# A change to a kernel

A Trainium2 kernel in Tile. Each change is traced through the code before it is run; then its result is given, and at the end why.

## The inputs

From the reference program:

~~~python
D_MODEL = 1024
BATCH = 1
SEQ = 256
DEPTH = 2
CONV_W = D_MODEL // 4
CONV_WIDTH = 31
DIFF_HEADS = 4
DIFF_HD = D_MODEL // 16
DIFF_VD = 2 * DIFF_HD
DN_HEADS = 4
DN_HD = D_MODEL // 16
DN_CONV = 5
DN_CHUNK = 64
Q_BLOCK = 128
ROPE_THETA = 10000.0
MIX_WIDTH = CONV_W + DIFF_HEADS * DIFF_VD + DN_HEADS * DN_HD
D_FF = 11 * D_MODEL // 4
N_EXPERTS = 8
TOP_K = 2
D_FF_EXPERT = 7 * D_MODEL // 2
N_DENSE = (DEPTH + 1) // 2
N_MOE = DEPTH // 2
DEEPNORM_ALPHA = (2 * DEPTH) ** 0.25
DEEPNORM_BETA = (8 * DEPTH) ** -0.25
LN_EPS = 1e-5
PROJ_SIZES = (2 * CONV_W,
              DIFF_HEADS * 2 * DIFF_HD,
              DIFF_HEADS * 2 * DIFF_HD,
              DIFF_HEADS * DIFF_VD,
              3 * DN_HEADS * DN_HD,
              DN_HEADS * DN_HD,
              2 * DN_HEADS,
              2 * DN_HEADS)
PROJ_DIM = sum(PROJ_SIZES)
DEPTH_2 = 1
GRID_W = 64
N_HEADS = 8
N_KV_HEADS = 2
HEAD_DIM = 64
GQA_GROUP = N_HEADS // N_KV_HEADS
LRU_BLOCKS = 8
LRU_C = 8.0
def setup_inputs(seed=0):
    out = dict(first_inputs(seed))
    for name, value in second_inputs(seed + 1).items():
        if name != "x":
            out[name + "_2"] = value
    return out
def setup_inputs(seed=0):
    import zlib
    import numpy as np
    out = dict(_drawn_inputs(seed))
    spreads = {}
    factors = {'conv_dw_b': 2.954,
     'conv_ln_g': 5.244,
     'conv_ln_b': 4.141,
     'diff_subln_g': 4.656,
     'dn_norm_g': 8.0,
     'norm1_g_2': 3.325,
     'q_norm_g_2': 25.804,
     'k_norm_g_2': 29.026,
     'ba_f_2': 64.0,
     'bx_f_2': 33.913,
     'ba_b_2': 64.0,
     'bx_b_2': 46.804,
     'norm2_g_2': 14.404,
     'up_conv_b_2': 29.499,
     'final_g_2': 7.941,
     'lru_conv_b_2': 7.78}
    for name, (base, spread) in spreads.items():
        noise = np.random.default_rng([zlib.crc32(name.encode()), seed]).standard_normal(out[name].shape)
        drawn = base * np.exp(spread * noise) if base else spread * noise
        out[name] = __import__('jax').numpy.asarray(drawn.astype(out[name].dtype))
    for name, factor in factors.items():
        out[name] = (out[name] * factor).astype(out[name].dtype)
    return out
~~~

## The kernel

This version passes the check below. Parts that the changes do not touch are left out, as marked.

~~~python
import math
from contextlib import ExitStack, nullcontext
import numpy as np
import concourse.bass as bass
import concourse.tile as tile
from concourse import mybir
from concourse._compat import with_exitstack
F32 = mybir.dt.float32
F32R = mybir.dt.float32r
I32 = mybir.dt.int32
AF = mybir.ActivationFunctionType
OP = mybir.AluOpType
AX = mybir.AxisListType
PSUM = bass.MemoryType.PSUM
S = 256
D = 1024
P = 128
ORDER = ("ddggddddcaadacgadadaacdadd", "ddggdcddddaagadaacaacdddad")
PATS = (("G", "G", "", "G", "VVG", "VG"), ("VG", "", "G", "G", "VG", "G"))
TAPS = 2
STEPS = "R mb E B3 RT ET bk kd qd szg rot0 rot1 vv pT qdT wT qkT Q2 oc".split()
ENGS = ("VVVGGVGVGGAAAAAAAAA", "VGVVVVVGGGAAAAAAVVA")
HOLD = (2, 2)
HOLD0 = 4
WARM = (6, 4, 14, 0)
WARM0 = 38
ORDER2 = "lllqqqqlqyylllqq"
PATS2 = ("VG", "G", "VG", "VG", "VVG")
WIDE = 192
FOLLOW = ((0, 1, 0, 1, 0, 1, 0), (1, 0, 1, 0, 1, 0, 1), (2, 3, 2, 3, 2, 3, 2), (1, 0, 1, 0, 1, 0, 1))
MORE = 3
KT = D // P
ALPHA = 4.0 ** 0.25
LN_EPS = 1e-5
UNIT = 4 * 272
CONST_COLS = {}
# ... lines 37 to 40 left out
    same = half[:, None] == half[None, :]
    m = np.arange(64)
    out = []
    def put(name, a):
        a = np.asarray(a, np.float32).reshape(P, -1)
        CONST_COLS[name] = (sum(x.shape[1] for x in out), a.shape[1])
        out.append(a)
# ... lines 48 to 84 left out
CONSTS = constants()
class K:
    def __init__(self, tc, ctx, a):
        self.tc, self.ctx, self.a = tc, ctx, a
        self.nc = tc.nc
        self.V, self.A, self.G, self.T = self.nc.vector, self.nc.scalar, self.nc.gpsimd, self.nc.tensor
        self.const = self.pool("const", 1)
        self.wp = self.pool("wp", 1)
        self.xp = self.pool("xp", 1)
        self.ps = ctx.enter_context(tc.tile_pool(name="ps", bufs=1, space=PSUM))
# ... lines 95 to 99 left out
        self.half_neg = self.const.tile([P, 1], F32, name="half_neg")
        self.G.memset(self.half_neg, -0.5)
        self.zero = self.const.tile([P, P], F32R, name="zero")
# ... lines 103 to 105 left out
    def pool(self, name, bufs):
        return self.ctx.enter_context(self.tc.tile_pool(name=name, bufs=bufs))
    def consts(self, pool, a, b, eng=None):
        self.n += 1
        t = pool.tile([P, b - a], F32, name=f"cst{a}_{self.n}")
        (eng or self.A).dma_start(t, self.a["cst"][:, a:b])
        self.cst.append((a, b, t))
    def c(self, name, pat=None, **kw):
        o, n = CONST_COLS[name]
        a, b, t = [x for x in self.cst if x[0] <= o < x[1]][-1]
        ap = t[:, o - a:o - a + n]
        return ap.rearrange(pat, **kw) if pat else ap
    def bank(self, tag="mm", bufs=None):
        self.n += 1
        bufs = bufs or 4
        return self.ps.tile([P, 512], F32, tag=tag, name=f"{tag}{self.n}", bufs=bufs)
    def load(self, ap, n=4096):
        src = self.raws[self.chunk % len(self.raws)]
        self.chunk += 1
        raw = src[0].tile([P, 4096], F32, tag="raw", name=f"raw{self.chunk}", bufs=src[1]) if isinstance(src, tuple) else src
        self.nc.sync.dma_start(raw[:, :n], ap)
        return raw
    def split(self, src, shape, H=None, L=None, eng=None):
        self.n += 1
        hold = None
        if H is None:
            a, b = shape
            if self.hold:
                eng, hold = self.hold.pop(0)
            H = self.wp.tile([P, UNIT], F32R, tag="wH", name=f"wH{self.n}", bufs=4)[:, :a * b].rearrange(
                "p (a b) -> p a b", a=a)
            L = self.wp.tile([P, UNIT], F32R, tag="wL", name=f"wL{self.n}", bufs=4)[:, :a * b].rearrange(
                "p (a b) -> p a b", a=a)
        self.A.copy(H, src)
        with self.tc.issue_after(hold.ins) if hold else nullcontext():
            (eng or self.V).tensor_tensor(L, src, H.bitcast(F32), OP.subtract)
        return H, L
    def mm3(self, out, lh, ll, rh, rl, start, stop):
        self.T.matmul(out, lhsT=lh, rhs=rh, start=start, stop=False)
        self.T.matmul(out, lhsT=lh, rhs=rl, start=False, stop=False)
        return self.T.matmul(out, lhsT=ll, rhs=rh, start=False, stop=stop)
    def transpose(self, out, in_):
        n = in_.shape[0]
        self.tlast = self.T.transpose(out, in_, self.c("ident")[:n, :n])
    def rsqrt(self, out, src, scale, eps):
        self.V.tensor_scalar(out, src, scale, eps, op0=OP.mult, op1=OP.add)
        n = out.shape[1]
        return self.G.tensor_tensor(out, out, self.half_neg.to_broadcast([P, n]), OP.pow)
    def to_T(self, xn, HT, LT, width=D, t=None, tag="mm"):
        m = min(4, width // P)
        if t is None:
            for t in range(2):
                self.to_T(xn[:, t], HT, LT, width, t, tag)
        else:
            for k in range(0, width // P, m):
# ... lines 161 to 164 left out
                o = (slice(None), slice(k, k + m), slice(t * P, (t + 1) * P))
                ca = self.A.copy(HT[o], v)
                last = self.V.tensor_tensor(LT[o], v, HT[o].bitcast(F32), OP.subtract)
            return last, ca
    def xT_tiles(self, name):
        return (self.xp.tile([P, KT, S], F32R, tag="xTH", name=name + "H", bufs=1),
                self.xp.tile([P, KT, S], F32R, tag="xTL", name=name + "L", bufs=1))
    def load_x(self, xT, xH, xL):
        for i in range(2):
            ks = slice(i * 4, i * 4 + 4)
            xf = self.load(xT[:, i * 1024:i * 1024 + 1024], 1024)[:, 0:1024].rearrange("p (k s) -> p k s", k=4)
            self.split(xf, None, xH[:, ks], xL[:, ks])
    def unit_eng(self, pat):
        self.un = getattr(self, "un", -1) + 1
        return self.G if pat and pat[self.un % len(pat)] == "G" else self.V
    def step(self, name):
        return {"V": self.V, "G": self.G, "A": self.A}[ENGS[self.layer][STEPS.index(name)]]
    def copy(self, name, out, in_):
        e = self.step(name)
        (e.copy if e is self.A else e.tensor_copy)(out, in_)
    def scale(self, name, out, in_, by):
        e = self.step(name)
        e.mul(out, in_, by) if e is self.A else e.tensor_scalar(out, in_, by, None, op0=OP.mult)
    def proj_T2(self, b, src, xH, xL, pat=None):
        for j in range(2):
            H, L = self.split(src[:, :, j * P:j * P + P], (KT, P), eng=self.unit_eng(pat))
            for k in range(KT):
                last = self.mm3(b[:, j * 256:j * 256 + 256], H[:, k], L[:, k], xH[:, k, :], xL[:, k, :], k == 0,
                                k == KT - 1)
        return last
    def proj_nat(self, outs, src, m, xH, xL, k0=0, first=0, last=KT - 1, pat=None):
        n, N = src.shape[1:]
        for j0 in range(0, n, m):
            H, L = self.split(src[:, j0:j0 + m], (m, N), eng=self.unit_eng(pat))
            for j in range(m):
                k = k0 + j0 + j
                for t in range(2):
                    xs = slice(t * P, (t + 1) * P)
                    self.mm3(outs[t], xH[:, k, xs], xL[:, k, xs], H[:, j], L[:, j], k == first, k == last)
    def layer_norm(self, r, t, g, b, add=None):
        V = self.V
# ... lines 206 to 219 left out
    def row(self, ap, tag="row", bufs=1):
        self.n += 1
        r = self.mp.tile([P, D], F32, tag=tag, name=f"row{self.n}", bufs=bufs)
        self.A.dma_start(r, ap.partition_broadcast(P))
        return r
    def add_norm(self, xn, t, acc, g, b):
        def add(n, r):
            self.V.scalar_tensor_tensor(r, r, ALPHA, acc[n], op0=OP.mult, op1=OP.add)
        return self.layer_norm(xn, t, g, b, add)
    def rms(self, xn, t, g, dst, add=None):
# ... lines 230 to 242 left out
    def warm(self, n, after=None):
        b = self.bank()
        z = self.zero[:, None, :].to_broadcast([P, 4, P])
        with self.tc.issue_after(after.ins) if after else nullcontext():
            for i in range(n):
                last = self.T.matmul(b.rearrange("p (a b) -> p a b", a=4), lhsT=self.zero, rhs=z, start=i == 0, stop=i == n - 1)
        return last
    def finish(self, xn, p, mm, HT, LT, after=None):
        if WARM[0]:
            self.warm(WARM[0], mm)
        for t in range(2):
            last, self.last = self.to_T(xn[:, t], HT, LT, t=t)
            if after:
                after(t)
            if t == 0 and mm and WARM[1]:
                self.warm(WARM[1], self.tlast)
        self.hold = [(self.G, p)] * HOLD[0] + [(self.V, last)] * HOLD[1]
    def softplus(self, x, out, tag):
        V = self.V
        ax, ex, z2 = (self.sm(list(x.shape), tag + c, 1) for c in "abc")
        V.scalar_tensor_tensor(ax, x, -1.0, x, op0=OP.mult, op1=OP.max)
        self.A.activation(ex, ax, AF.Exp, scale=-1.0)
        V.tensor_scalar(ax, ex, 2.0, None, op0=OP.add)
# ... lines 266 to 271 left out
        V.scalar_tensor_tensor(out, out, 1.0, ex, op0=OP.add, op1=OP.mult)
        V.tensor_scalar(ax, x, 0.0, None, op0=OP.max)
        V.scalar_tensor_tensor(out, out, 2.0, ax, op0=OP.mult, op1=OP.add)
    def sm(self, shape, tag, bufs=4):
        self.n += 1
        return self.mp.tile(shape, F32, tag="sm_" + tag, name=f"sm_{tag}{self.n}", bufs=bufs)
    def wk(self, cols, tag, bufs):
        self.n += 1
        return self.mp.tile([P, cols], F32, tag=tag, name=f"{tag}{self.n}", bufs=bufs)
    def mixer(self, layer, xn, xH, xL, after):
        V, A, G, T, a = self.V, self.A, self.G, self.T, self.a
# ... lines 283 to 285 left out
        def part(o, cols):
            r = self.load(w_in[P * o:P * (o + KT * cols)].rearrange("(p n) -> p n", p=P), KT * cols)
            return r[:, 0:KT * cols].rearrange("p (k f) -> p k f", k=KT)
# ... lines 289 to 294 left out
        pp = self.mp.tile([P, 98 + 512], F32, tag="pp", name=f"pp{layer}")
        dma(pp, a["mix_p"][layer])
        rows = self.mp.tile([P, 464], F32, tag="rows", name=f"rows{layer}")
# ... lines 298 to 302 left out
        else:
            rw = self.sm([P, KT, 8], "rw", 1)
            dma(rw, a["router"])
            self.rr = self.xp.tile([P, KT, 16], F32R, name="rr")
            A.copy(self.rr[:, :, 0:8], rw)
            G.tensor_tensor(self.rr[:, :, 8:16], rw, self.rr[:, :, 0:8].bitcast(F32), OP.subtract)
        def kz():
            kb = self.bank("acc")
            self.proj_T2(kb, rk, xH, xL)
            zb = [self.bank("acc"), self.bank("acc")]
            self.proj_nat([z[:, :272] for z in zb], rz, 4, xH, xL)
            return kb, zb
        def qv(i):
            b = self.bank()
            self.proj_T2(b, rqv[:, :, i * 256:i * 256 + 256], xH, xL, pat=PATS[layer][0])
            return b
# ... lines 319 to 325 left out
        held = None
        for g in ORDER[layer]:
            if g == "c" and held is not None:
                with self.tc.issue_after(held.ins):
                    next(gens[g], None)
            else:
                r = next(gens[g], None)
                if g == "a" and r is not None:
                    held = r
        for g in gens:
            assert next(gens[g], 0) == 0, g
        acc = [[self.bank("acc") for n in range(2)] for t in range(2)]
        wos = [self.load(a["w_o"][layer, n])[:, :4096].rearrange("p (k f) -> p k f", k=KT) for n in range(2)]
        for u in range(2):
            for n in range(2):
                self.proj_nat([acc[0][n], acc[1][n]], wos[n][:, u * 2:u * 2 + 2], 2, yH, yL, u * 2, pat=PATS[layer][5])
        HL = [(n, u * 2, self.split(wos[n][:, u * 2:u * 2 + 2], (2, 512), eng=self.unit_eng(PATS[layer][5])))
              for n in range(2) for u in (2, 3)]
        after = after()
        for t in range(2):
            ts = slice(t * P, (t + 1) * P)
            for n, k0, (H, L) in HL:
                for j in range(2):
                    k = k0 + j
                    mm = self.mm3(acc[t][n], yH[:, k, ts], yL[:, k, ts], H[:, j], L[:, j], False, k == KT - 1)
            after(t, acc[t], mm, yH, yL)
        return yH, yL
    def after_mixer(self, layer, xn):
        g, b = self.row(self.a["ln"][layer, 0], "s5"), self.row(self.a["ln"][layer, 1], "s2")
        def after(t, acc, mm, yH, yL):
            p = self.add_norm(xn, t, acc, g, b)
            if t == 1:
                self.finish(xn, p, mm, yH, yL, (lambda t: self.logits(t, yH, yL)) if layer == 1 else None)
        return after
    def gates(self, rows, shared):
        V, A, G, T = self.V, self.A, self.G, self.T
# ... lines 362 to 364 left out
        for t in range(2):
            V.tensor_copy(gb[:, t], zb[t][:, 256:272])
        dth = lambda ap: ap.rearrange("p d (t h) -> p d t h", t=2)
        beta, beth, xa, pz, g = (self.sm([P, 2, 8], t, 1) for t in ("beta", "beth", "xa", "pz", "g"))
        A.activation(dth(beth), gb[:, :, 0:8].rearrange("p t (d h) -> p d t h", d=2), AF.Tanh, scale=0.5)
        nega = self.sm([P, 8], "nega", 1)
        A.activation(nega, a_log, AF.Exp)
# ... lines 372 to 377 left out
        V.tensor_scalar(beta, beth, 1.0, 0.5, op0=OP.add, op1=OP.mult)
        V.tensor_scalar(beth, beta, 0.5, None, op0=OP.mult)
# ... lines 380 to 388 left out
        G.tensor_scalar(ng, norm_g, 0.5, None, op0=OP.mult)
        th = self.wk(512, "t512", 4)
        for t in range(2):
            ts = slice(t * 256, t * 256 + 256)
            A.activation(th[:, ts], zb[t][:, 0:256], AF.Tanh, scale=0.5)
            V.scalar_tensor_tensor(sz[:, ts], th[:, ts], 1.0, zb[t][:, 0:256], op0=OP.add, op1=OP.mult)
        r3 = sz.rearrange("p (r d) -> p r d", d=64)
        self.step("szg").tensor_tensor(r3, r3, ng[:, None, :].to_broadcast([P, 8, 64]), OP.mult)
        shared["sz"] = sz
    def spread(self, dst, eng, vec, mask):
        eng.tensor_tensor(dst.rearrange("p (d r m) -> p d r m", d=2, m=64),
                          vec[:, :, :, None].to_broadcast([P, 2, 8, 64]),
                          self.c(mask, "p (d m) -> p d m", d=2)[:, :, None, :].to_broadcast([P, 2, 8, 64]), OP.mult)
    def decay(self, dst, src, bd):
        bd = self.c(bd, "p (d c) -> p d c", d=2)
        for d in range(2):
            b = self.bank("acc")
            self.T.matmul(b, lhsT=bd[:, d], rhs=src[:, d * 512:d * 512 + 512], start=True, stop=True)
            self.A.activation(dst[:, d * 512:d * 512 + 512], b, AF.Exp)
    def deltanet(self, kz, qv, pp, rows, yH, yL, shared):
        V, A, G, T = self.V, self.A, self.G, self.T
# ... lines 410 to 413 left out
        def short(i, src):
            for j in range(2):
                sr, dst, jj = src[:, j * 256:j * 256 + 256], cq[:, i, j], 2 * i + j
                A.activation(dst, sr, AF.Copy, scale=cw[:, jj * 5 + 2:jj * 5 + 3])
                for tap in (0, 1, 3, 4):
                    off = tap - 2
                    lo, hi = max(0, -off), S - max(0, off)
                    V.scalar_tensor_tensor(dst[:, lo:hi], sr[:, lo + off:hi + off], cw[:, jj * 5 + tap:jj * 5 + tap + 1],
                                           dst[:, lo:hi], op0=OP.mult, op1=OP.add)
            th = self.wk(512, "t512", 4).rearrange("p (j s) -> p j s", j=2)
            A.activation(th, cq[:, i], AF.Tanh, scale=0.5)
            V.scalar_tensor_tensor(cq[:, i], th, 1.0, cq[:, i], op0=OP.add, op1=OP.mult)
        def natural(i):
            b = self.bank("acc")
            for t in range(2):
                for j in range(2):
                    self.transpose(b[:, t * 256 + j * P:t * 256 + j * P + P], cq[:, i, j, t * P:(t + 1) * P])
            return b
        qkn = self.slot("qkn").rearrange("p (i n) -> p i n", i=2)
        def unit(i, scale):
            b = natural(i)
            sq = self.wk(512, "t512", 4)
# ... lines 436 to 484 left out
        W = self.wk(512, "t512", 4)[:, 0:256].rearrange("p (i j) -> p i j", i=16)
# ... lines 486 to 490 left out
        def flip(out, src):
            fo, fs = out.rearrange("p i j -> p (i j)"), src.rearrange("p i j -> p (i j)")
            V.tensor_scalar(fo, fs, mf, None, op0=OP.mult)
            V.scalar_tensor_tensor(fo, fs[:, ::-1], mbk, fo, op0=OP.mult, op1=OP.add)
# ... lines 495 to 525 left out
        def padded(tag, src):
            t = self.slot(tag).rearrange("p (s m) -> p s m", m=64)
            A.activation(t[:, :, 0:32], src, AF.Copy, scale=sel32[:, 0:1])
            V.tensor_scalar(t[:, :, 32:64], src, sel32[:, 1:2], None, op0=OP.mult)
            return t
# ... lines 531 to 535 left out
        Q = self.wk(512, "t512", 4).rearrange("p (s m) -> p s m", m=32)
# ... lines 537 to 562 left out
        TT = self.slot("TT").rearrange("p (s m) -> p s m", m=64)
# ... lines 564 to 574 left out
        RT, ET = self.slot("RT"), self.slot("ET")
# ... lines 576 to 593 left out
        V.tensor_scalar(eG8, eG, 0.125, None, op0=OP.mult)
        def scaled(dst, nat, vec, eng=V):
            n = vec.shape[1]
            eng.tensor_tensor(dst.rearrange("p (d r n) -> p d r n", d=n, n=64),
                            nat.rearrange("p (r n) -> p r n", n=64)[:, None].to_broadcast([P, n, 8, 64]),
                            vec[:, :, :, None].to_broadcast([P, n, 8, 64]), OP.mult)
            return dst.rearrange("p (s m) -> p s m", m=64)
# ... lines 601 to 606 left out
        QK = ET.rearrange("p (s m) -> p s m", m=64)
# ... lines 608 to 610 left out
        for d in range(2):
            qd = scaled(self.wk(512, "t512", 4), qkn[:, 0], eG8[:, d:d + 1], self.step("qd"))
            b = self.bank("acc")
            for r in range(4):
                self.transpose(b[:, r * P:(r + 1) * P], qd[:, 2 * r:2 * r + 2].rearrange("p s m -> p (s m)"))
            self.copy("qdT", qdT[:, d * 512:d * 512 + 512], b)
        qdT = qdT.rearrange("p (d t e c) -> p d t e c", d=2, t=2, e=2)
        yield
        u, wT = self.slot("u").rearrange("p (s n) -> p s n", s=4), self.slot("wT")
        for d in range(2):
# ... lines 621 to 624 left out
            for h2 in range(2):
# ... lines 626 to 628 left out
                else:
                    A.copy(u[hv[h2], 1 - h2::2], src[:, ::-1])
        for h2 in range(2):
            hs = hv[h2]
            b = self.bank("acc")
            for d in range(2):
                for r in range(8):
                    o = (d * 4 + r // 2) * 64
                    T.matmul(b[hv[r % 2], o:o + 64], lhsT=bk[hs, d * 8 + r], rhs=TT[hs, d * 8 + r], start=True, stop=True)
            self.copy("wT", wT[:, h2 * 512:h2 * 512 + 512], b)
        wT = wT.rearrange("p (a d t e c) -> p a d t e c", a=2, d=2, t=2, e=2)
        yield
        o = [self.bank("acc"), self.bank("acc")]
        xb = [self.bank("acc"), self.bank("acc")]
        for b in o:
            T.matmul(b[:, 0:P], lhsT=self.zero, rhs=self.zero, start=True, stop=False)
        St = None
        for st in range(4):
            where = []
            for d in range(2):
                n = st if d == 0 else 3 - st
                where.append((n // 2, n % 2, hv[n % 2]))
            vnew = self.wk(256, "vnew", 1).rearrange("p (r e n) -> p r e n", r=2, e=2)
            us = u[:, st].rearrange("p (r e n) -> p r e n", r=2, e=2)
            if st:
                for e in range(2):
                    for d, (t, h2, hs) in enumerate(where):
                        for hp in range(2):
                            T.matmul(xb[e][hs, hp * 64:hp * 64 + 64], lhsT=wT[hv[e], h2, d, t, hp], rhs=St[hv[e], d, hp], start=True, stop=True)
                    V.tensor_tensor(vnew[:, :, e], us[:, :, e], xb[e][:, 0:128].rearrange("p (r n) -> p r n", r=2), OP.subtract)
            else:
                V.tensor_copy(vnew, us)
            if st < 3:
                Sn = self.wk(256, "S", 2).rearrange("p (d e n) -> p d e n", d=2, e=2)
                for d, (t, h2, hs) in enumerate(where):
                    if st:
                        V.tensor_tensor(Sn[:, d], St[:, d], dS[:, h2, d, t, :, None].to_broadcast([P, 2, 64]), OP.mult)
                    for h in range(4):
                        T.matmul(xb[h2][hv[h % 2], 128 + (h // 2) * 64:192 + (h // 2) * 64], lhsT=kd[hs, d * 8 + t * 4 + h],
                                 rhs=vnew[hs, h // 2, h % 2], start=True, stop=True)
                    sb = xb[h2][:, 128:256].rearrange("p (e n) -> p e n", e=2)
                    if st:
                        V.tensor_tensor(Sn[:, d], Sn[:, d], sb, OP.add)
# ... lines 672 to 684 left out
        sz = shared["sz"]
        r3 = lambda ap: ap.rearrange("p (r d) -> p r d", d=64)
        yield
        o4 = ob.rearrange("p (r e n) -> p e r n", e=2, n=64)
        b4 = lambda h2, ap: ap[hv[h2]].rearrange("p (x r n) -> p x r n", n=64, r=4)
        for h2 in range(2):
            self.copy("oc", o4[hv[h2], ::1 - 2 * h2], b4(h2, o[h2]))
        for h2 in range(2):
            d_ = o4[hv[h2], 1 - h2]
# ... lines 694 to 702 left out
    def slot(self, tag):
        share = {"R": "s0", "RT": "s6", "mb": "s2", "E": "s3", "ET": "s4", "qkn": "s5", "Bm": "s0", "TT": "s1", "Tp": "s7", "Qp": "s2",
                 "bv": "s2", "bk": "cq", "kd": "s6", "qdT": "s7", "u": "s0", "wT": "s3"}
        return self.wk(1024, share[tag], 1)
    def conv_branch(self, raw, xH, xL, pp, yH, yL, layer):
        V, A, G, T = self.V, self.A, self.G, self.T
        cb = []
        raw = raw()
        for u in range(2):
            b = self.bank()
            self.proj_T2(b, raw[:, :, u * 256:u * 256 + 256], xH, xL, pat=PATS[layer][4])
            cb.append(b.rearrange("p (j s) -> p j s", j=2))
        w, wb, g, lb = pp[:, 0:62], pp[:, 62:64], pp[:, 64:66], pp[:, 66:68]
        cv = lambda n=512: self.wk(n, "cv", 3).rearrange("p (j s) -> p j s", j=2)
        hg = self.sm([P, 4], "hg", 1)
        G.tensor_scalar(w, w, 0.5, None, op0=OP.mult)
        G.tensor_scalar(hg, pp[:, 64:68], 0.5, None, op0=OP.mult)
        pw = pp[:, 98:610].rearrange("p (k f) -> p k f", k=2)
        G.tensor_scalar(pw, pw, 0.5, None, op0=OP.mult)
        th = cv()
        A.activation(th, cb[1], AF.Tanh, scale=0.5)
        cp = cv(572)
        G.memset(cp, 0.0)
        V.scalar_tensor_tensor(cp[:, :, 15:271], th, 1.0, cb[0], op0=OP.add, op1=OP.mult)
        acc = cv()
        yield
        prod = self.wk(1024, "t32", 1).rearrange("p (k s) -> p k s", k=4)
        for j in range(2):
            tw = w[:, j * 31:j * 31 + 31]
            A.activation(acc[:, j], cp[:, j, 15:271], AF.Identity, scale=tw[:, 15:16], bias=wb[:, j:j + 1])
            if j < TAPS:
                for k in range(31):
                    if k != 15:
                        V.scalar_tensor_tensor(acc[:, j], cp[:, j, k:k + 256], tw[:, k:k + 1], acc[:, j], op0=OP.mult, op1=OP.add)
            else:
                for k0, n in ((0, 4), (4, 4), (8, 4), (12, 3), (16, 4), (20, 4), (24, 4), (28, 3)):
                    win = cp[:, j, k0:k0 + 256]
                    win = bass.AP(tensor=win.tensor, offset=win.offset, ap=[win.ap[0], [1, n], [1, 256]])
                    G.tensor_tensor(prod[:, :n], win, tw[:, k0:k0 + n, None].to_broadcast([P, n, 256]), OP.mult)
                    while n > 1:
                        h = n // 2
                        G.tensor_tensor(prod[:, :h], prod[:, :h], prod[:, n - h:n], OP.add)
                        n -= h
                    G.tensor_tensor(acc[:, j], acc[:, j], prod[:, 0], OP.add)
        yield
        b = self.bank()
        for j in range(2):
            T.matmul(b[:, 0:256], lhsT=self.c("ones"), rhs=acc[:, j], start=j == 0, stop=j == 1)
        V.scalar_tensor_tensor(acc, b[:, None, 0:256].to_broadcast([P, 2, 256]), -1.0 / 256, acc, op0=OP.mult, op1=OP.add)
        sq = cv()
        A.activation(sq, acc, AF.Square)
        for t in range(2):
            for j in range(2):
# ... lines 756 to 758 left out
        self.rsqrt(rs, rs, 1.0 / 256, LN_EPS)
        dg = self.wk(256, "cv", 3)
        for t in range(2):
            ts = slice(t * P, (t + 1) * P)
            V.tensor_scalar(dg[:, ts], self.c("ident"), rs[:, t:t + 1], None, op0=OP.mult)
            T.matmul(b[:, ts], lhsT=self.c("ones"), rhs=dg[:, ts], start=True, stop=True)
        V.tensor_tensor(acc, acc, b[:, None, 0:256].to_broadcast([P, 2, 256]), OP.mult)
        th, u = cv(), cv()
        for j in range(2):
            A.activation(th[:, j], acc[:, j], AF.Tanh, scale=hg[:, j:j + 1], bias=hg[:, 2 + j:3 + j])
            A.activation(u[:, j], acc[:, j], AF.Identity, scale=g[:, j:j + 1], bias=lb[:, j:j + 1])
        V.scalar_tensor_tensor(u, th, 1.0, u, op0=OP.add, op1=OP.mult)
        for f in range(2):
# ... lines 772 to 775 left out
    def diff_attention(self, raws, xH, xL, rows, lambda_init, yH, yL, layer):
        V, A, G, T = self.V, self.A, self.G, self.T
# ... lines 778 to 783 left out
        V.reduce_sum(l2, pr, axis=AX.X)
# ... lines 785 to 788 left out
        for i in range(2):
# ... lines 790 to 792 left out
            for t in range(2):
# ... lines 794 to 801 left out
                for h in range(4):
                    self.transpose(b[:, h * P:(h + 1) * P], t1[:, h * P:(h + 1) * P])
                self.copy(f"rot{i}", dst[:, :, t * P:(t + 1) * P], b.rearrange("p (h s) -> p h s", h=4))
            qkT.append(dst)
            yield
# ... lines 807 to 810 left out
        for t in range(2):
            self.copy("vv", v[:, t], bs[t])
        yield
        for t in range(2):
            for hp in range(2):
# ... lines 816 to 829 left out
                for h in range(2):
                    for m in range(2):
                        A.activation(pt[:, m, h], sh[m][:, h], AF.Exp, bias=mx[:, m, h:h + 1], scale=0.125,
                                     accum_out=sm[:, m, h:h + 1])
                rc, es = self.sm([P, 2], "arc"), self.sm([P, 2], "aes")
# ... lines 835 to 841 left out
                pT, ob = pt[:, 1], sb[1][:, 0:256]
                self.copy("pT", pT, sh[0])
                for h in range(2):
                    for k in range(2):
# ... lines 846 to 852 left out
                G.tensor_tensor(rs, rs, self.half_neg.to_broadcast([P, 2]), OP.pow)
                for h in range(2):
                    ds = slice(h * P, (h + 1) * P)
                    V.scalar_tensor_tensor(yd[:, ds], ob[:, ds], rs[:, h:h + 1], gs, op0=OP.mult, op1=OP.mult)
                    self.transpose(sb[0][:, ds], yd[:, ds])
                o = (slice(None), slice(4 + 2 * hp, 6 + 2 * hp), slice(t * P, (t + 1) * P))
                self.split(sb[0][:, 0:256].rearrange("p (k s) -> p k s", k=2), None, yH[o], yL[o])
        yield last
    def ffn_wide(self, xH, xL, chunks, post, after):
        acc = [[self.bank("acc") for n in range(2)] for t in range(2)]
        total = sum(c[0] for c in chunks) // 2
        units, pend = [], []
        def down(items, after=None):
            HL = [(i, j, hH, hL, self.split(src[:, j:j + 1], (1, D))) for hH, hL, src, i in items for j in range(2)]
            for t in range(2):
                ts = slice(t * P, (t + 1) * P)
                for n in range(2):
                    for i, j, hH, hL, (H, L) in HL:
                        ns = slice(n * 512, n * 512 + 512)
                        mm = self.mm3(acc[t][n], hH[:, j, ts], hL[:, j, ts], H[:, 0, ns], L[:, 0, ns],
                                 i == 0 and j == 0, i == total - 1 and j == 1)
                if after:
                    after(t, acc[t], mm)
        f0 = 0
        for nf, pa, pb, pd in chunks:
            cols = nf * P
            ra, rb, rd = (self.load(p, KT * cols) for p in (pa, pb, pd))
            ra, rb = (r[:, :KT * cols].rearrange("p (k f) -> p k f", k=KT) for r in (ra, rb))
            rd = rd[:, :KT * cols].rearrange("p (f d) -> p f d", d=D)
            for u in range(nf // 2):
                banks = []
                for r in (ra, rb):
                    b = self.bank()
                    self.proj_T2(b, r[:, :, u * 256:u * 256 + 256], xH, xL)
                    banks.append(b)
                h = post(banks[0], banks[1], f0 + 2 * u)
                self.n += 1
                hH = self.mp.tile([P, 2, S], F32R, tag="hH", name=f"hH{self.n}", bufs=2)
                hL = self.mp.tile([P, 2, S], F32R, tag="hL", name=f"hL{self.n}", bufs=2)
                self.split(h, None, hH, hL)
                units.append((hH, hL, rd[:, 2 * u:2 * u + 2], len(units)))
                if 1 < len(units) < total:
                    down(units[-2:-1])
            f0 += nf
        down(units[-2:], after)
    def swiglu(self, ba, bb, f):
        s = self.wk(512, "ff", 3)
        self.A.activation(s, ba, AF.Silu)
        self.V.tensor_tensor(s, s, bb, OP.mult)
        return s.rearrange("p (j s) -> p j s", j=2)
    def logits(self, t, xH, xL):
        if t == 0:
            self.lg = self.bank()
        bv = self.lg[:, t * 16:t * 16 + 16]
        ts = slice(t * P, (t + 1) * P)
        for k in range(KT):
            self.T.matmul(bv, lhsT=xH[:, k, ts], rhs=self.rr[:, k], start=k == 0, stop=False)
            last = self.T.matmul(bv, lhsT=xL[:, k, ts], rhs=self.rr[:, k], start=False, stop=k == KT - 1)
        if t == 1 and WARM[2]:
            self.warm(WARM[2], last)
    def route(self):
        V, A, G, T, a = self.V, self.A, self.G, self.T, self.a
        scratch, used = self.wk(1024, "rscr", 1), [0]
        def take(shape):
            n = math.prod(shape[1:])
            ap = scratch[:, used[0]:used[0] + n]
            used[0] += n
            names = "xyz"[:len(shape) - 1]
            return ap.rearrange(f"p ({' '.join(names)}) -> p {' '.join(names)}", **dict(zip(names, shape[1:])))
        self.consts(self.mp, CONST_COLS["split2"], CONSTS.shape[1])
        bv = self.lg[:, 0:32].rearrange("p (t e) -> p t e", t=2)
# ... lines 924 to 934 left out
        def pick(dst, src, mx):
            V.reduce_max(mx, src, axis=AX.X)
            V.tensor_tensor(eq, src, bc(mx), OP.is_equal)
            low = self.c("low8", "p (e f) -> p e f", e=8)
            for t in range(2):
                V.tensor_tensor(pr[:, t], eq[:, t, None, :].to_broadcast([P, 8, 8]), low, OP.mult)
            V.reduce_sum(dst, pr, axis=AX.X)
            V.scalar_tensor_tensor(dst, dst, 0.0, eq, op0=OP.is_equal, op1=OP.mult)
# ... lines 943 to 948 left out
        V.tensor_scalar(g1, e2, 1.0, None, op0=OP.add)
# ... lines 950 to 973 left out
        V.reduce_sum(rank, ahead, axis=AX.X)
        io = self.c("iota")
        R = ahead
        V.tensor_tensor(R, rank[:, None, :].to_broadcast([P, 7, 7]), io[:, 0:7, None].to_broadcast([P, 7, 7]), OP.is_equal)
        def by_rank(dst, src, n):
            for i in range(n):
                V.tensor_tensor(tie, R, src(i)[:, None, :].to_broadcast([P, 7, 7]), OP.mult)
                V.reduce_sum(dst(i), tie, axis=AX.X)
        ids, ns = take([P, 7]), take([P, 7])
        by_rank(lambda i: ids, lambda i: io[:, 1:8], 1)
        idi = self.xp.tile([P, 8], I32, name="idi")
        V.tensor_copy(idi[:, 0:7], ids)
        pl, cm = self.xp.tile([P, 2, 8], F32, name="pl"), s8("cm")
# ... lines 987 to 995 left out
        cmp_ = self.xp.tile([P, 2, 8, 2], F32R, name="combp")
# ... lines 997 to 999 left out
    def gather(self, xnH, xnL, pl, parts):
        V, A, T = self.V, self.A, self.T
        iota, got = self.c("iota"), []
        for narrow, r, slot0 in parts:
            self.n += 1
            oh = self.mp.tile([P, 2, P], F32R, tag="oh", name=f"oh{self.n}", bufs=6)
# ... lines 1006 to 1009 left out
            else:
                g = self.xp.tile([P, KT, S], F32R, tag="xTH", name=f"g{self.n}", bufs=1)
# ... lines 1012 to 1036 left out
    def scatter(self, got, cmp_, xacc, scale):
        V, A, T = self.V, self.A, self.T
        tile = lambda n, tag: self.mp.tile([P, n], F32R, tag=tag, name=f"{tag}{self.n}", bufs=1)
        half = [slice(n * 512, n * 512 + 512) for n in range(2)]
        todo = []
        for narrow, r, oh, x in got:
# ... lines 1043 to 1048 left out
            o = self.mp.tile([P, S], F32R, tag="ohT", name=f"ohT{self.n}", bufs=3)
# ... lines 1050 to 1076 left out
    def experts(self, jobs, steps, xnH, xnL, pl, cmp_, xacc, scale, between=None):
        V, A, T = self.V, self.A, self.T
        def side(out, lhsT, rhs, start, stop):
            n = rhs.shape[1] // 2
            for i in range(2):
                T.matmul(out[i * 64:i * 64 + 64], lhsT=lhsT, rhs=rhs[:, i * n:i * n + n], start=start, stop=stop)
        def down(c, hs, rd):
            rd = rd.rearrange("p (f d) -> p f d", d=D)
            for narrow, h in hs:
                acc = self.accs[narrow]
                for j in range(4):
                    ends = (c == 0 and j == 0, c == 6 and j == 3)
                    if narrow:
                        side(acc[0], h[:, j % 2, (j // 2) * 64:(j // 2) * 64 + 64], rd[:, j], *ends)
                    else:
                        H, L = self.split(rd[:, j:j + 1], (1, D))
                        for n in range(2):
                            ns = slice(n * 512, n * 512 + 512)
                            self.mm3(acc[n], h[0][:, j], h[1][:, j], H[:, 0, ns], L[:, 0, ns], *ends)
        got = {}
        def gather(n):
            j, c = steps[n]
            if c == 0:
                got[j] = self.gather(xnH, xnL, pl, jobs[j][1])
        def last():
            nonlocal scale
            (j, c), hs = pend
            rd, put = self.load(jobs[j][0](c, 2)), None
            if c == 6:
                put = self.scatter(got[j], cmp_, xacc, scale)
                scale = 1.0
                next(put)
            return c, hs, rd, put
        gather(0)
        pend, rest = None, None
        for n, (j, c) in enumerate(steps):
# ... lines 1113 to 1120 left out
            for i in range(2):
                raw = raws[i].rearrange("p (k f) -> p k f", k=KT)
                for narrow, x, b in banks:
                    for k in range(KT):
# ... lines 1125 to 1127 left out
                        else:
                            if k % 2 == 0:
                                H, L = self.split(raw[:, k:k + 2], (2, 512))
# ... lines 1131 to 1148 left out
            for narrow, s in ss:
# ... lines 1150 to 1153 left out
                if narrow:
                    h = self.mp.tile([P, 2, P], F32, tag="hN", name=f"hN{self.n}", bufs=1)
                    A.copy(h, v)
                else:
                    h = [self.mp.tile([P, 4, P], F32R, tag=t, name=f"{t}{self.n}", bufs=1) for t in ("hH", "hL")]
# ... lines 1159 to 1164 left out
        *lo, put = last()
        list(rest or ())
        down(*lo)
        list(put)
    def moe(self, xn):
        V, A, nc, a = self.V, self.A, self.nc, self.a
        w = a["moe"]
        self.raws, self.chunk = [(self.wp, 3)] * 3 + [(self.mp, MORE)] * MORE, 0
        xnH = self.mp.tile([P, 2, D], F32R, tag="xnH", name="xnH")
        xnL = self.mp.tile([P, 2, D], F32R, tag="xnL", name="xnL")
# ... lines 1175 to 1178 left out
        regs = {}
        def part(r):
            if r == 0:
                return lambda c, j: w[0, c, j]
            def ap(c, j):
                if r not in regs:
                    regs[r] = nc.sync.value_load(idi[0:1, r - 1:r], min_val=0, max_val=7)
                return w[bass.ds(regs[r], 1), c, j].rearrange("o p n -> (o p) n")
            return ap
        b = [self.bank("acc") for i in range(4)]
        self.accs = {0: b[0:2], 1: b[2:3], 2: b[3:4]}
        self.gx = self.xp.tile([P, KT, 4, 64], F32, tag="xTL", name="gx", bufs=1)
        self.slot64 = -1
        jobs = [(part(0), [(0, 0, 0)]), (part(2), [(0, 2, 0)]), (part(1), [(0, 1, 0), (1, 1, P)]), (part(3), [(0, 3, 0)])]
        narrow = [(j, c) for j in range(4, 8) for c in range(7)]
        jobs += [(part(r), [(2, r, 0)]) for r in range(4, 8)]
        steps = []
        for j, follow in enumerate(FOLLOW):
            for c, n in enumerate(follow):
# ... lines 1198 to 1213 left out
        h = self.mp.tile([P, 2, D], F32, tag="xnH", name="h1", bufs=1)
        mm = self.warm(WARM[3]) if WARM[3] else None
        for t in range(2):
            self.layer_norm(xn, t, g, b)
        for t in range(2):
            p, *_ = self.rms(xn, t, g2, h)
        xH, xL = self.xT_tiles("b2")
        self.finish(h, p, mm, xH, xL)
        return xH, xL, ahead
    def block2_loads(self, n0, n1):
        parts = {"l": [(0, 512)], "q": [(512, 512), (1024, 256)], "y": [(1280, 512)]}
        order = sorted(parts, key=ORDER2.index)
        raws = []
        for g in order:
            for o, n in parts[g]:
                if n0 <= len(raws) < n1:
                    r = self.load(self.a["w_in2"][P * KT * o:P * KT * (o + n)].rearrange("(p n) -> p n", p=P), KT * n)
                    raws.append((g, r[:, 0:KT * n].rearrange("p (k f) -> p k f", k=KT)))
                else:
                    raws.append((g, None))
        return [r for r in raws if r[1] is not None]
    def block2_in(self, xn, xH, xL, ahead):
        V, A, G, T, a = self.V, self.A, self.G, self.T, self.a
        lp = self.mp.tile([P, 44], F32, tag="lp", name="lp")
        A.dma_start(lp, a["lru_p"])
        gr = self.mp.tile([P, 128], F32, tag="gr", name="gr")
        A.dma_start(gr, a["qk_g"].partition_broadcast(P))
        self.consts(self.mp, CONST_COLS["split"], CONST_COLS["split2"])
        lw = self.mp.tile([P, 16, P], F32, tag="lw", name="lw")
# ... lines 1243 to 1247 left out
        gens = {
            "y": self.lru_gate(raws("y")[0], xH, xL, gy),
            "l": self.lru(raws("l")[0], xH, xL, yH, yL, lp, lw, gy),
            "q": self.gqa(*raws("q"), xH, xL, yH, yL, gr),
        }
        for g in ORDER2:
            next(gens[g], None)
        for g in gens:
            assert next(gens[g], 0) == 0, g
        acc = [[self.bank("acc") for n in range(2)] for t in range(2)]
        wos = [self.load(a["w_out2"][n])[:, :4096].rearrange("p (k f) -> p k f", k=KT) for n in range(2)]
        for k in (4, 6):
            for n in range(2):
                self.proj_nat([acc[0][n], acc[1][n]], wos[n][:, k:k + 2], 2, yH, yL, k, 4, -1)
        HL = [(n, k, self.split(wos[n][:, k:k + 2], (2, 512))) for n in range(2) for k in (0, 2)]
        h = self.wk(2048, "h2", 1).rearrange("p (t d) -> p t d", t=2)
        g, rms = self.row(a["rows2"][1]), []
        for t in range(2):
            ts = slice(t * P, (t + 1) * P)
            for n, k, (H, L) in HL:
                for j in range(2):
                    mm = self.mm3(acc[t][n], yH[:, k + j, ts], yL[:, k + j, ts], H[:, j], L[:, j], False, k + j == 3)
            rms.append(self.rms(xn, t, g, h, lambda n, r: V.tensor_tensor(r, r, acc[t][n], OP.add)))
            p = next(rms[t])
        for r in rms:
            list(r)
        self.finish(h, p, mm, yH, yL)
        return h, yH, yL
    def block2(self, xn, xH, xL, ahead):
        V, A, G, T, a = self.V, self.A, self.G, self.T, self.a
        h, xH, xL = self.block2_in(xn, xH, xL, ahead)
        up = self.mp.tile([P, 48 * 4], F32, tag="upp", name="upp")
        A.dma_start(up, a["up_p"])
        cw = up[:, 0:144].rearrange("p (f k) -> p f k", k=3)
        def post(bg, bv, f):
            outs = []
            for b, f0 in ((bg, f), (bv, f + 24)):
                s = self.wk(1024, "l4", 8)[:, 0:512]
                for j in range(2):
                    d, sr, fj = s[:, j * 256:j * 256 + 256], b[:, j * 256:j * 256 + 256], f0 + j
                    A.activation(d, sr, AF.Identity, scale=cw[:, fj, 1:2], bias=up[:, 144 + fj:145 + fj])
                    V.scalar_tensor_tensor(d[:, 1:], sr[:, :-1], cw[:, fj, 0:1], d[:, 1:], op0=OP.mult, op1=OP.add)
                    V.scalar_tensor_tensor(d[:, :-1], sr[:, 1:], cw[:, fj, 2:3], d[:, :-1], op0=OP.mult, op1=OP.add)
# ... lines 1291 to 1295 left out
        g, rms = self.row(a["rows2"][2]), []
        def after(t, acc, mm):
            rms.append(self.rms(xn, t, g, h, lambda n, r: V.tensor_tensor(r, r, acc[n], OP.add)))
            next(rms[t])
            if t == 1:
                for t in range(2):
                    for n in rms[t]:
                        self.nc.sync.dma_start(a["out"][t * P:(t + 1) * P, n], h[:, t, n])
        self.ffn_wide(xH, xL, [(4, f[c, 0], f[c, 1], f[c, 2]) for c in range(6)], post, after)
    def lru_gate(self, ry, xH, xL, gy):
        for u in range(2):
            b = self.bank("acc")
            self.proj_T2(b, ry[:, :, u * 256:u * 256 + 256], xH, xL, pat=PATS2[0])
            self.A.activation(gy[:, 2 * u:2 * u + 2], b.rearrange("p (j s) -> p j s", j=2), AF.Gelu_apprx_tanh)
            yield
    def lru(self, rx, xH, xL, yH, yL, lp, lw, gy):
        V, A, G, T, a = self.V, self.A, self.G, self.T, self.a
# ... lines 1313 to 1331 left out
        V.tensor_scalar(gh, gb, 0.5, None, op0=OP.mult)
# ... lines 1333 to 1363 left out
            G.tensor_tensor(sq, sq, ig, OP.mult) if PATS2[4][d:d + 1] == "G" else V.tensor_tensor(sq, sq, ig, OP.mult)
# ... lines 1365 to 1370 left out
        V.scalar_tensor_tensor(hs[0], hs[0], 0.5, gy, op0=OP.mult, op1=OP.mult)
        self.split(hs[0], None, yH[:, 4:8], yL[:, 4:8])
    def gqa(self, rq, rkv, xH, xL, yH, yL, gr):
        V, A, G, T, a = self.V, self.A, self.G, self.T, self.a
# ... lines 1375 to 1466 left out
def forward(ctx, tc, a):
# ... lines 1468 to 1470 left out
    xn = k.xp.tile([P, 2, D], F32, name="xn")
    lnr = a["ln"]
    for layer in range(2):
        with tc.tile_pool(name=f"mix{layer}", bufs=1, reuse_waits="tile") as k.mp:
            xH, xL = k.mixer(layer, xn, xH, xL, lambda: k.after_mixer(layer, xn))
        with tc.tile_pool(name=f"ffn{layer}", bufs=1, reuse_waits="tile") as k.mp:
            if layer == 0:
# ... lines 1478 to 1483 left out
                nH, nL = k.xT_tiles("l1")
                def after(t, acc, mm):
                    p = k.add_norm(xn, t, acc, g, b)
                    if t == 1:
                        k.finish(xn, p, mm, nH, nL)
# ... lines 1489 to 1492 left out
    with tc.tile_pool(name="b2", bufs=1, reuse_waits="tile") as k.mp:
        k.block2(xn, xH, xL, ahead)
def tiles(w, cols, groups=None):
    k, n = w.shape
    w = w.reshape(k // P, P, n).transpose(1, 0, 2)
    return [np.ascontiguousarray(w[:, :, o:o + m]).reshape(-1) for o, m in cols]
def chan(v):
    v = np.moveaxis(np.asarray(v), -1, 0)
    return np.moveaxis(v.reshape((v.shape[0] // P, P) + v.shape[1:]), 0, 1)
def pack(i):
# ... lines 1503 to 1524 left out
    out["ln"] = np.ascontiguousarray(np.stack([f["ln1_g"], f["ln1_b"], f["ln2_g"], f["ln2_b"]], 1))
    def gated(wa, wb, wd, nfs):
        parts, o = [], 0
        for nf in nfs:
            n = nf * P
            parts += tiles(wa[:, o:o + n], [(0, n)]) + tiles(wb[:, o:o + n], [(0, n)])
            parts.append(np.ascontiguousarray(wd[o:o + n].reshape(nf, P, D).transpose(1, 0, 2)).reshape(-1))
            o += n
        return np.concatenate(parts)
# ... lines 1534 to 1558 left out
def kernel(**inputs):
# ... lines 1560 to 1563 left out
    for name, v in pack(inputs).items():
        key = f"in_{name}_dram"
        arrays[key] = np.ascontiguousarray(v)
        a[name] = nc.dram_tensor(key, v.shape, mybir.dt.from_np(v.dtype), kind="ExternalInput").ap()
    a["out"] = nc.dram_tensor("out_0_dram", (S, D), F32, kind="ExternalOutput").ap()
# ... lines 1569 to 1574 left out
~~~

## The check

Each version is built for the chip and then run in the instruction-level simulator with its race detector on. The run must end, and the outputs must be finite and agree with the reference within bounds. A version can fail by a data race, a semaphore race, a deadlock, NaN or inf, wrong values, a read of memory that it has not written, or a refusal by the build. The simulator fills memory that was never written with NaN and refuses most reads of bytes that still belong to an earlier tile. Tile gives a tile its slot at its first write; tiles of one tag take their slots in the order in which the code first writes them, while other ready work may be reordered; a deadlock over slots is found when the kernel is built.

## Change 1, to the kernel above

~~~diff
--- before.py
+++ after.py
@@ -17,7 +17,6 @@
 P = 128
 ORDER = ("ddggddddcaadacgadadaacdadd", "ddggdcddddaagadaacaacdddad")
 PATS = (("G", "G", "", "G", "VVG", "VG"), ("VG", "", "G", "G", "VG", "G"))
-TAPS = 2
 STEPS = "R mb E B3 RT ET bk kd qd szg rot0 rot1 vv pT qdT wT qkT Q2 oc".split()
 ENGS = ("VVVGGVGVGGAAAAAAAAA", "VGVVVVVGGGAAAAAAVVA")
 HOLD = (2, 2)
@@ -117,8 +116,10 @@
         return ap.rearrange(pat, **kw) if pat else ap
     def bank(self, tag="mm", bufs=None):
         self.n += 1
-        bufs = bufs or 4
+        bufs = bufs or {"mm": 4, "acc": 3, "one": 1}[tag]
         return self.ps.tile([P, 512], F32, tag=tag, name=f"{tag}{self.n}", bufs=bufs)
+    def four(self):
+        return [self.bank(t) for t in ("acc", "acc", "acc", "one")]
     def load(self, ap, n=4096):
         src = self.raws[self.chunk % len(self.raws)]
         self.chunk += 1
@@ -334,7 +335,8 @@
                     held = r
         for g in gens:
             assert next(gens[g], 0) == 0, g
-        acc = [[self.bank("acc") for n in range(2)] for t in range(2)]
+        acc = self.four()
+        acc = [acc[0:2], acc[2:4]]
         wos = [self.load(a["w_o"][layer, n])[:, :4096].rearrange("p (k f) -> p k f", k=KT) for n in range(2)]
         for u in range(2):
             for n in range(2):
@@ -639,7 +641,7 @@
         wT = wT.rearrange("p (a d t e c) -> p a d t e c", a=2, d=2, t=2, e=2)
         yield
         o = [self.bank("acc"), self.bank("acc")]
-        xb = [self.bank("acc"), self.bank("acc")]
+        xb = [self.bank("acc"), self.bank("one")]
         for b in o:
             T.matmul(b[:, 0:P], lhsT=self.zero, rhs=self.zero, start=True, stop=False)
         St = None
@@ -724,26 +726,15 @@
         cp = cv(572)
         G.memset(cp, 0.0)
         V.scalar_tensor_tensor(cp[:, :, 15:271], th, 1.0, cb[0], op0=OP.add, op1=OP.mult)
-        acc = cv()
-        yield
-        prod = self.wk(1024, "t32", 1).rearrange("p (k s) -> p k s", k=4)
+        acc, sums = cv(), self.bank("one").rearrange("p (j s) -> p j s", j=2)
+        yield
         for j in range(2):
             tw = w[:, j * 31:j * 31 + 31]
-            A.activation(acc[:, j], cp[:, j, 15:271], AF.Identity, scale=tw[:, 15:16], bias=wb[:, j:j + 1])
-            if j < TAPS:
-                for k in range(31):
-                    if k != 15:
-                        V.scalar_tensor_tensor(acc[:, j], cp[:, j, k:k + 256], tw[:, k:k + 1], acc[:, j], op0=OP.mult, op1=OP.add)
-            else:
-                for k0, n in ((0, 4), (4, 4), (8, 4), (12, 3), (16, 4), (20, 4), (24, 4), (28, 3)):
-                    win = cp[:, j, k0:k0 + 256]
-                    win = bass.AP(tensor=win.tensor, offset=win.offset, ap=[win.ap[0], [1, n], [1, 256]])
-                    G.tensor_tensor(prod[:, :n], win, tw[:, k0:k0 + n, None].to_broadcast([P, n, 256]), OP.mult)
-                    while n > 1:
-                        h = n // 2
-                        G.tensor_tensor(prod[:, :h], prod[:, :h], prod[:, n - h:n], OP.add)
-                        n -= h
-                    G.tensor_tensor(acc[:, j], acc[:, j], prod[:, 0], OP.add)
+            A.activation(sums[:, j], cp[:, j, 15:271], AF.Identity, scale=tw[:, 15:16], bias=wb[:, j:j + 1])
+            for k in range(31):
+                if k != 15:
+                    V.scalar_tensor_tensor(sums[:, j], cp[:, j, k:k + 256], tw[:, k:k + 1], sums[:, j], op0=OP.mult, op1=OP.add)
+            A.copy(acc[:, j], sums[:, j])
         yield
         b = self.bank()
         for j in range(2):
@@ -859,7 +850,8 @@
                 self.split(sb[0][:, 0:256].rearrange("p (k s) -> p k s", k=2), None, yH[o], yL[o])
         yield last
     def ffn_wide(self, xH, xL, chunks, post, after):
-        acc = [[self.bank("acc") for n in range(2)] for t in range(2)]
+        acc = self.four()
+        acc = [acc[0:2], acc[2:4]]
         total = sum(c[0] for c in chunks) // 2
         units, pend = [], []
         def down(items, after=None):
@@ -1185,7 +1177,7 @@
                     regs[r] = nc.sync.value_load(idi[0:1, r - 1:r], min_val=0, max_val=7)
                 return w[bass.ds(regs[r], 1), c, j].rearrange("o p n -> (o p) n")
             return ap
-        b = [self.bank("acc") for i in range(4)]
+        b = self.four()
         self.accs = {0: b[0:2], 1: b[2:3], 2: b[3:4]}
         self.gx = self.xp.tile([P, KT, 4, 64], F32, tag="xTL", name="gx", bufs=1)
         self.slot64 = -1
@@ -1254,7 +1246,8 @@
             next(gens[g], None)
         for g in gens:
             assert next(gens[g], 0) == 0, g
-        acc = [[self.bank("acc") for n in range(2)] for t in range(2)]
+        acc = self.four()
+        acc = [acc[0:2], acc[2:4]]
         wos = [self.load(a["w_out2"][n])[:, :4096].rearrange("p (k f) -> p k f", k=KT) for n in range(2)]
         for k in (4, 6):
             for n in range(2):
~~~

### Trace

1. The diff, hunk by hunk.
 - `TAPS` is deleted.
 - `bank()`: tag "acc" goes from 4 slots to 3, and a new tag "one" has 1 slot. `four()` returns three "acc" banks and one "one" bank.
 - mixer: the four output accumulators come from `four()`, regrouped `acc[0:2]`, `acc[2:4]`.
 - deltanet: `xb[1]` moves from "acc" to "one".
 - conv_branch: the tap sum moves from the SBUF tile `acc` to `sums`, a "one" bank viewed as [P, 2, 256], and `A.copy` brings it back. `prod`, the tile of tag "t32", and the GpSimd arm go away.
 - ffn_wide, moe, block2_in: four accumulators from `four()`.

2. PSUM space. Each bank tile is [P, 512] fp32, which is 2 KiB, one bank. Before: mm 4 + acc 4 = 8. After: 4 + 3 + 1 = 8. The Trainium skill's PSUM page gives 8 banks per partition, so it fits exactly. The dictionary would raise a KeyError for a tag outside mm, acc and one. In the passing code a third tag with default `bufs` would have needed 12 banks, so no hidden call can use one.

3. Names. The printed use of `TAPS` was `if j < TAPS`, and it is gone. With `TAPS = 2` and j in 0, 1 the GpSimd arm never ran, so no instruction or wait leaves with it. `prod` was never written. Removing it can only shrink the demand on "t32".

4. Shapes from `four()`. The list is [acc, acc, acc, one]; `acc[0:2]` and `acc[2:4]` give acc[t][n] with t, n in 0..1, as the comprehension did. In moe, `b[0:2]`, `b[2:3]`, `b[3:4]` are lists as before. The indices agree.

5. Operands of the new conv chain. `A.activation(sums[:, j], cp[:, j, 15:271], ...)` writes 256 fp32 to PSUM at byte 0 or 1024 of the bank: a 4-byte dtype, so legal for ScalarE. Each `V.scalar_tensor_tensor(sums[:, j], cp[:, j, k:k + 256], tw[...], sums[:, j], ...)` has one tensor input in SBUF and one in PSUM. Is the limit of one PSUM tensor input met? Yes: `cp` is SBUF and the pointer scalar `tw` is SBUF. GpSimd touches only `cp`, through its memset, never `sums`.

6. Values. For j = 0 the centre tap k = 15 is written with its bias, then 30 taps are added: k = 0 (window 0:256), a middle one k = 16 (16:272), last k = 30 (30:286). `cp` has 572/2 = 286 columns per j, so the last window ends at its edge. The order of additions is the old one, in fp32. `A.copy(acc[:, j], sums[:, j])` fills both halves before `lhsT=self.c("ones"), rhs=acc[:, j]` reads them. No `has_written` bit matters, since no matmul accumulates into `sums`.

7. Could ScalarE write `sums[:, 1]` while VectorE adds into `sums[:, 0]`? Both halves are in one bank and the same quadrants, which would be a collision if concurrent. They belong to one tile, and Tile serialises two engines on the same bank of a tensor. The same tracking orders each copy after tap 30. Closed by dependency tracking on `sums`.

8. "cv" slots (3). The first writes run th, cp, then acc, which is now first written by `A.copy` in the second c step. The next tile, `sq`, takes the slot of `th`, whose last reader was the write of `cp`. The rotation is unchanged.

9. The "one" tag. In the mixer its tiles are `sums`, `xb[1]` and the fourth of `four()`. `sums` is requested before the yield but first written after it, and both halves are written and copied within that same conv step. Can its release depend on `xb[1]`? It needs only `cp`, `w`, `wb` and the "cv" slot for `acc`; nothing there reads deltanet. `xb[1]` is used in the printed loop for st = 0..3: state updates for st 0..2 at columns 128:256, and products for st 1..3 at 0:64 and 64:128. Its uses do not need `sums`. In both layers' ORDER the second c (index 13, and 17) precedes the last several d steps. `issue_after(held.ins)` adds edges only for instructions on the engine of `held`, a TensorE matmul, and this conv step has none there, so it makes no cycle.

10. Recurrence. `o` holds 2 acc, `xb[0]` a third, `xb[1]` the one bank: 3 + 1, exactly filled. Does anything inside allocate another acc? Not in the printed lines; 672 to 684 are left out. `St` and `Sn` are SBUF. Each xb matmul has `start=True`; as in the old layout, clearing bits leaves finished columns' data intact. `o` is freed by the "oc" copies and the adds after them, which need SBUF only.

11. The start of deltanet. `kz()` takes `kb`, `zb[0]`, `zb[1]`: all 3 acc slots. A fourth acc tile, such as `natural(i)`, now needs a release. Is that circular? `kb` is presumably drained by `short`, though the call is in left-out lines. `zb` is drained by gates: `V.tensor_copy(gb[:, t], zb[t][:, 256:272])`, then the tanh and the `sz` products. That tanh writes a "t512" tile, whose turn comes after earlier t512 tiles. So with `zb` held, one acc slot serves deltanet where there were two. A cycle would need a stage holding two acc banks together before gates drains `zb`.

12. Test of that on the printed stages: `natural` takes one bank; `decay` one per d, drained by Exp; the qd loop one per d, drained by "qdT"; wT one per h2, drained by its copy. Each works with a single slot. Lines 436 to 484 and 495 to 593 are left out, as is the placement of gates' yields; no printed line shows a pair. Nothing is claimed there.

13. Other phases. The mixer's four accumulators start after every generator has ended, so `o` and `xb` have readers that need none of them. ffn_wide follows `add_norm`, which drains acc[t]; `finish`, `warm` and `to_T` use mm. In moe all four banks were already taken under the old 4 slots, so any concurrent helper had to use mm. `lru_gate` holds one acc at a time; lru and gqa are largely left out.

14. Weighing. No race, bounds or legality fault was found; values keep their order. The riskiest new access is the VectorE accumulation into the "one" bank beside ScalarE's writes, closed by the same-tile bank ordering and `A.copy(acc[:, j], sums[:, j])`. The remaining risk is a slot deadlock over the 3 acc banks in left-out lines of deltanet, attention or block 2. The forecast is a pass, with deadlock the main alternative.

Verdict before the run: it passes the check (chance of passing: 69 in 100).

### Result

The version passed the check. It also gave the right result on a Trainium2 chip.

## Why change 1 passed

A near version deadlocked:

~~~text
DeadlockException: Deadlock detected!
Tile raw13_1953 (needed by I-1954, InstDMACopy from kernel.py::127) is waiting for a slot of tag 'raw' of pool 'wp' (bufs=3); all of that tag's slots are held by raw10_1735, raw11_1737, raw12_1951.
Tile wH211_1803 (needed by I-1805, InstTensorCopy from kernel.py::140) is waiting for a slot of tag 'wH' of pool 'wp' (bufs=4); all of that tag's slots are held by wH207_1739, wH208_1755, wH209_1771, wH210_1787.
Tile acc190_1577 (needed by I-1588, InstMatmult from kernel.py::669) is waiting for a slot of tag 'acc' of pool 'ps' (bufs=3); all of that tag's slots are held by acc187_1574, acc188_1575, acc189_1576.
[cut]
~~~

From that version to this one:

~~~diff
--- before.py
+++ after.py
@@ -642,5 +642,5 @@
         yield
         o = [self.bank("acc"), self.bank("acc")]
-        xb = [self.bank("acc"), self.bank("acc")]
+        xb = [self.bank("acc"), self.bank("one")]
         for b in o:
             T.matmul(b[:, 0:P], lhsT=self.zero, rhs=self.zero, start=True, stop=False)
~~~

The tightest place is the deltanet recurrence. `o` takes two "acc" banks and `xb` two more tiles, and all four live through the whole `st` loop: `o` is opened by the zero matmuls before it and read by the "oc" copies after it, while `xb` is rewritten on each trip. The change cuts "acc" to 3 slots, so four "acc" tiles cannot be live together. `xb = [self.bank("acc"), self.bank("one")]` makes the demand 3 + 1, exactly the slots there are.

The near version kept `xb = [self.bank("acc"), self.bank("acc")]`. Its message shows `acc190_1577` waiting for a slot of tag 'acc' with bufs=3, all held by `acc187_1574`, `acc188_1575`, `acc189_1576`: four consecutive tiles, very likely the two of `o` and the two of `xb`. The waiting instruction, I-1588, is an InstMatmult, which fits the `T.matmul` into `xb[h2]`. The waits on 'raw' and 'wH' are likely the weight stream stopped behind it.

The rule comes from the code's slot counts and the message. In the kernel before the change, `bufs or 4` gave "acc" four slots. `sums` shares the "one" slot but needs nothing from `xb`, and its last reader is `A.copy(acc[:, j], sums[:, j])`.

The trace in hindsight. The forecast was right. Step 10 decided it: `o` holds 2 acc, `xb[0]` a third, `xb[1]` the one bank, "3 + 1, exactly filled". The near version's four "acc" tiles fail on that same count. Step 9 closed the other side, that `sums` can be freed without `xb[1]`.

Step 9's "index 13, and 17" is right, counting from 0: five d follow in the first ORDER string and four in the second. Step 5 is too narrow in "GpSimd touches only `cp`": `G.tensor_scalar(w, w, 0.5, None, op0=OP.mult)` also writes `w`, from which `tw` is cut. Both are in SBUF and GpSimd never touches `sums`, so its conclusion stands.

Steps 11 and 12 rested partly on left-out lines, with `kb` "presumably drained". Step 13 left lru and gqa open. The pass settles those doubts about slots: the build found no deadlock over the three "acc" banks.

To carry over. When a change takes a slot from a PSUM tag, count for each phase the tiles of that tag that are live together, the recurrence's long-lived banks above all, and check that a tile moved to a one-slot tag can be freed without its successor.
